# A change to a kernel

A Trainium2 kernel in Tile. Each change is traced through the code before it is run; then its result is given, and at the end why.

## The inputs

From the reference program:

~~~python
D_MODEL = 1024
BATCH = 1
SEQ = 256
DEPTH = 2
N_MIXERS = 2
N_A = (DEPTH + 1) // N_MIXERS
N_B = DEPTH // N_MIXERS
S5_WIDTH = D_MODEL
S5_GROUP = 16
S5_GROUPS = S5_WIDTH // S5_GROUP
S5_STATE = 64
S5_CHUNK = 128
S5_DT_MIN = 1e-3
S5_DT_MAX = 1e-1
N_HEADS = 8
HEAD_DIM = D_MODEL // N_HEADS
ATTN_WIDTH = N_HEADS * HEAD_DIM
MOBA_BLOCK = 256
MOBA_TOPK = 3
Q_BLOCK = 128
ROPE_THETA = 500000.0
ROT_DIM = HEAD_DIM // 4
D_FF = 2816
MACARON_WEIGHT = 0.5
EPS = 1e-6
kernel_name = 'hybrid_s5_moba_macaron'
_drawn_inputs = setup_inputs
def setup_inputs(seed: int = 0) -> dict:
    key = jax.random.key(seed)
    ks = jax.random.split(key, 24)
    f32 = jnp.float32
    nrm = lambda k, shape, scale: jax.random.normal(k, shape, f32) * scale
    x = nrm(ks[0], (BATCH, SEQ, D_MODEL), 1.0)
    ffn_norm = 1.0 + nrm(ks[1], (DEPTH, 2, D_MODEL), 0.02)
    ffn_w_gate = nrm(ks[2], (DEPTH, 2, D_MODEL, D_FF), D_MODEL ** -0.5)
    ffn_w_up = nrm(ks[3], (DEPTH, 2, D_MODEL, D_FF), D_MODEL ** -0.5)
    ffn_w_down = nrm(ks[4], (DEPTH, 2, D_FF, D_MODEL), D_FF ** -0.5)
    mix_norm = 1.0 + nrm(ks[5], (DEPTH, D_MODEL), 0.02)
    s5_w_in = nrm(ks[6], (N_A, D_MODEL, S5_WIDTH), D_MODEL ** -0.5)
    s5_a_re = -0.5 + nrm(ks[7], (N_A, S5_GROUPS, S5_STATE), 0.01)
    s5_a_im = math.pi * jnp.arange(S5_STATE, dtype=f32)[None, None, :] + nrm(ks[8], (N_A, S5_GROUPS, S5_STATE), 0.01)
    s5_log_dt = jax.random.uniform(ks[9], (N_A, S5_GROUPS), f32, math.log(S5_DT_MIN), math.log(S5_DT_MAX))
    s5_b_re = nrm(ks[10], (N_A, S5_GROUPS, S5_STATE, S5_GROUP), (2 * S5_GROUP) ** -0.5)
    s5_b_im = nrm(ks[11], (N_A, S5_GROUPS, S5_STATE, S5_GROUP), (2 * S5_GROUP) ** -0.5)
    s5_c_re = nrm(ks[12], (N_A, S5_GROUPS, S5_GROUP, S5_STATE), S5_STATE ** -0.5)
    s5_c_im = nrm(ks[13], (N_A, S5_GROUPS, S5_GROUP, S5_STATE), S5_STATE ** -0.5)
    s5_d = nrm(ks[14], (N_A, S5_WIDTH), 1.0)
    s5_w_glu = nrm(ks[15], (N_A, S5_WIDTH, S5_WIDTH), S5_WIDTH ** -0.5)
    s5_w_out = nrm(ks[16], (N_A, S5_WIDTH, D_MODEL), S5_WIDTH ** -0.5)
    moba_w_qkv = nrm(ks[17], (N_B, D_MODEL, 3 * ATTN_WIDTH), D_MODEL ** -0.5)
    moba_q_norm = 1.0 + nrm(ks[18], (N_B, HEAD_DIM), 0.02)
    moba_k_norm = 1.0 + nrm(ks[19], (N_B, HEAD_DIM), 0.02)
    moba_w_out = nrm(ks[20], (N_B, ATTN_WIDTH, D_MODEL), ATTN_WIDTH ** -0.5)
    return {'x': x, 'ffn_norm': ffn_norm, 'ffn_w_gate': ffn_w_gate, 'ffn_w_up': ffn_w_up,
            'ffn_w_down': ffn_w_down, 'mix_norm': mix_norm, 's5_w_in': s5_w_in,
            's5_a_re': s5_a_re, 's5_a_im': s5_a_im, 's5_log_dt': s5_log_dt,
            's5_b_re': s5_b_re, 's5_b_im': s5_b_im, 's5_c_re': s5_c_re, 's5_c_im': s5_c_im,
            's5_d': s5_d, 's5_w_glu': s5_w_glu, 's5_w_out': s5_w_out,
            'moba_w_qkv': moba_w_qkv, 'moba_q_norm': moba_q_norm, 'moba_k_norm': moba_k_norm,
            'moba_w_out': moba_w_out}
def setup_inputs(seed=0):
    import zlib
    import numpy as np
    out = dict(_drawn_inputs(seed))
    spreads = {}
    factors = {'ffn_norm': 3.451,
     'mix_norm': 5.563,
     's5_a_re': 8.0,
     's5_b_re': 2.82,
     's5_b_im': 2.855,
     's5_c_re': 2.825,
     's5_c_im': 2.855,
     'moba_q_norm': 8.0,
     'moba_k_norm': 8.0}
    for name, (base, spread) in spreads.items():
        noise = np.random.default_rng([zlib.crc32(name.encode()), seed]).standard_normal(out[name].shape)
        drawn = base * np.exp(spread * noise) if base else spread * noise
        out[name] = __import__('jax').numpy.asarray(drawn.astype(out[name].dtype))
    for name, factor in factors.items():
        out[name] = (out[name] * factor).astype(out[name].dtype)
    return out
~~~

## The kernel

This version passes the check below. Parts that the changes do not touch are left out, as marked.

~~~python
import math
from contextlib import ExitStack
import numpy as np
import concourse.bass as bass
import concourse.tile as tile
from concourse import mybir
from concourse._compat import with_exitstack
F32 = mybir.dt.float32
F32R = mybir.dt.float32r
AF = mybir.ActivationFunctionType
OP = mybir.AluOpType
AX = mybir.AxisListType
# ... lines 13 to 27 left out
class Stream:
# ... lines 29 to 84 left out
    def pump(self, n=1):
        while n > 0 and self.can() and self.old(self.halves[self.ns][0]):
            self.split()
            n -= 1
    def get(self, u, i):
        s = self.first[u] + i
        while self.ns <= s:
            assert self.can(), (s, self.ns, self.nd)
            self.split()
        return self.hl[s][:2]
    def release(self, u, i):
        s = self.first[u] + i
        self.slots.append(self.hl.pop(s)[2])
@with_exitstack
def trunk_kernel(ctx: ExitStack, tc, x, ffn_norm, ffn_w_gate, ffn_w_up, ffn_w_down, mix_norm,
# ... lines 100 to 108 left out
    sp = ctx.enter_context(tc.tile_pool(name="small", bufs=2))
    fp = ctx.enter_context(tc.tile_pool(name="ffn", bufs=2))
    pp = ctx.enter_context(tc.tile_pool(name="ps", bufs=1, space=bass.MemoryType.PSUM))
    dp = ctx.enter_context(tc.tile_pool(name="scratch", bufs=1, space=bass.MemoryType.DRAM))
    def psM():
        return pp.tile([128, 512], F32, name="pM", tag="M", bufs=2)
    def psR():
        return pp.tile([128, 512], F32, name="pR", tag="R", bufs=2)
    def psA(i):
        return pp.tile([128, 512], F32, name=f"pA{i}", tag=f"A{i}", bufs=1)
    mm = nc.tensor.matmul
    NB = 8
# ... lines 121 to 125 left out
    where = {}
    GAIN = {"f00": None, "f01": 8, "f10": 16, "f11": 24, "s5": 32, "moba": 40}
    def add(key, load, gains=None):
        where[key] = len(units)
# ... lines 130 to 132 left out
        def f(t):
            v = t.rearrange("p (k c) -> p k c", c=512)
            cs = slice(j * 256, (j + 1) * 256)
            for k in range(0, 4, step):
                if ahead:
                    ahead.pop(0)()
                r = slice(a * 512 + k * 128, a * 512 + (k + step) * 128)
                for o, w in ((0, ffn_w_gate), (256, ffn_w_up)):
                    nc.sync.dma_start(v[:, k:k + step, o:o + 256],
                                      w[l, i, r, cs].rearrange("(k p) c -> p k c", p=128))
        return f
    def ld_rows(w, r0):
        def f(t):
            nc.sync.dma_start(t.rearrange("p (k c) -> p k c", c=1024),
                              w[r0:r0 + 256, :].rearrange("(k p) c -> p k c", p=128))
        return f
    def ld_cols(w, r0, c0):
        def f(t):
            nc.sync.dma_start(t.rearrange("p (k c) -> p k c", c=512),
                              w[r0:r0 + 512, c0:c0 + 512].rearrange("(k p) c -> p k c", p=128))
# ... lines 153 to 162 left out
        for nh in range(2):
# ... lines 164 to 190 left out
    ident = cst[:, 0:128]
# ... lines 192 to 224 left out
    st = Stream(nc, units, rp, hp)
    gT = cp.tile([128, 48], F32, name="gT")
    st.gT = gT
    def gains():
        ps = psR()
        nc.tensor.transpose(ps[:, 0:32], gn, ident[0:32, 0:32])
# ... lines 231 to 234 left out
    def more_gains():
        ps = psR()
        nc.tensor.transpose(ps[:, 0:16], gm2, ident[0:16, 0:16])
        nc.vector.tensor_copy(gT[:, 32:48], ps[:, 0:16])
    X = {}
    XP = [xp]
    Rr = {}
    def rsq(o, v, n):
# ... lines 243 to 246 left out
        nc.gpsimd.tensor_scalar(e, e, -0.5, 1.5, op0=OP.mult, op1=OP.add)
# ... lines 248 to 255 left out
    def prep(t, n, ph, sq=True):
        if (ph, "x") not in X:
            X.clear()
            X[ph, "x"] = True
            X["h"], X["l"] = home(XP[0], ph)
        hh = h[t][:, n * 512:(n + 1) * 512]
        ps = psR()
        pv = ps.rearrange("p (k c) -> p k c", c=128)
        for k in range(4):
            nc.tensor.transpose(pv[:, k, :], hh[:, k * 128:(k + 1) * 128], ident)
        xh, xl = (X[p][:, n * 4:n * 4 + 4, t * 128:t * 128 + 128] for p in "hl")
        nc.scalar.activation(xh, pv, AF.Copy)
        nc.vector.tensor_tensor(xl, pv, xh.bitcast(F32), op=OP.subtract)
        if sq:
            squares(t, n)
    def squares(t, n):
# ... lines 272 to 276 left out
        if n == 1:
            v = sp.tile([128, 1], F32, name="ms", tag="ms", bufs=4)
            nc.gpsimd.tensor_tensor(v, SS[t][:, 0:1], SS[t][:, 1:2], op=OP.add)
            nc.gpsimd.tensor_scalar(v, v, 1.0 / D, EPS, op0=OP.mult, op1=OP.add)
            r = sp.tile([128, 1], F32, name="rr", tag="rr", bufs=4)
            rsq(r, v, 1)
            Rr[t] = r
    RP = [None]
    def diag_of_r():
        for t in range(2):
            Rr["diag", t] = RP[0].tile([128, 128], F32, name="rdiag", tag="rdiag", bufs=2)
            nc.vector.tensor_scalar(Rr["diag", t], ident, Rr[t], None, op0=OP.mult)
    def rows_of_r():
        ps = psR()
        for t in range(2):
            mm(ps[:, t * 128:(t + 1) * 128], ones, Rr["diag", t], start=True, stop=True)
        Rr["row"] = RP[0].tile([128, 256], F32, name="rrow", tag="rrow", bufs=1)
        nc.vector.tensor_copy(Rr["row"], ps[:, 0:256])
    def finish(t, n, acc, scale):
        hh = h[t][:, n * 512:(n + 1) * 512]
        nc.vector.scalar_tensor_tensor(hh, acc, scale, hh, op0=OP.mult, op1=OP.add)
    def boundary(nxt, parts, acc, scale, mid=None, pumps=()):
        if nxt is not None and nxt[0] == "f":
            order = [(0, 0), (1, 0), (0, 1), (1, 1)]
        else:
            order = [(0, 0), (0, 1), (1, 0), (1, 1)]
        for i in range(2):
            for part in parts[:-1]:
                part(*order[i])
            if mid is not None and i == 0:
                mid()
        for i, (t, n) in enumerate(order):
            for part in parts[-1:] if i < 2 else parts:
                part(t, n)
            finish(t, n, acc[2 * t + n], scale)
            if nxt is None:
                store(t, n)
            elif i:
                prep(*order[i - 1], nxt)
            if i in pumps:
                st.pump()
    def entry_hooks(ph):
        return {2: [lambda: prep(1, 1, ph)]}
    def mm3(o, xh, xl, wh, wl, start, stop):
        mm(o, xh, wh, start=start, stop=False)
        mm(o, xh, wl, start=False, stop=False)
        mm(o, xl, wh, start=False, stop=stop)
    def product(o, t, uA, uB, hooks, pumps=(1, 5)):
        for k in range(8):
            for f in hooks.get(k, ()):
                f()
            u = (uA, uB)[k // 4]
            wh, wl = st.get(u, (k % 4) // 2)
            c = slice((k % 2) * 512, (k % 2) * 512 + 512)
            ts = slice(t * 128, t * 128 + 128)
            mm3(o, X["h"][:, k, ts], X["l"][:, k, ts], wh[:, c], wl[:, c], k == 0, k == 7)
            if k % 2:
                if k in pumps:
                    st.pump()
                if t == 1:
                    st.release(u, (k % 4) // 2)
    def bank_mm(acc, t, n, lh, ll, u, kks, first, last, tail=1):
        for kk in kks:
            wh, wl = st.get(u, kk)
            c = slice(n * 512, n * 512 + 512)
            xh, xl = (a[:, kk, t * 128:t * 128 + 128] for a in (lh, ll))
            o, stop = acc[2 * t + n], last and kk == kks[-1]
            mm(o, xh, wh[:, c], start=first and kk == kks[0], stop=False)
            mm(o, xh, wl[:, c], start=False, stop=False)
            w = 512 // tail
            for a in range(0, 512, w):
                mm(o[:, a:a + w], xl, wh[:, n * 512 + a:n * 512 + a + w], start=False, stop=stop)
# ... lines 349 to 354 left out
    def ffn(tag, nxt, hooks, fill, to_rows, to_columns):
        V = nc.vector
        acc = [None] * 4
        AT, AC = {}, {}
        def gu(j, t, hooks):
            us = [where[tag, "g", j, a] for a in range(2)]
            ps = psM()
            ts = slice(t * 128, t * 128 + 128)
            for k in range(8):
                for fn in hooks.get(k, ()):
                    fn()
                fill(0.7)
                wh, wl = st.get(us[k // 4], (k % 4) // 2)
                c = slice((k % 2) * 512, (k % 2) * 512 + 512)
                mm3(ps, X["h"][:, k, ts], X["l"][:, k, ts], wh[:, c], wl[:, c], k == 0, k == 7)
                if k % 2:
                    if k < 7 and (j, t, k) != (L, 1, 5):
                        st.pump()
                    if t == 1:
                        st.release(us[k // 4], (k % 4) // 2)
            gated(j, t, ps)
        def gu0():
            us = [where[tag, "g", 0, a] for a in range(2)]
            pt = [psA(2 * t) for t in range(2)]
            for q in range(4):
                u = us[q // 2]
                for t in range(2):
                    for f in hooks.get((q, t), ()):
                        f()
                    ts = slice(t * 128, t * 128 + 128)
                    fill(1.4)
                    wh, wl = st.get(u, q % 2)
                    for i, (part, w) in enumerate((("h", wh), ("l", wh), ("h", wl))):
                        for k in range(2):
                            mm(pt[t], X[part][:, 2 * q + k, ts], w[:, k * 512:k * 512 + 512],
                               start=q + i + k == 0, stop=q + i + k == 6)
                st.release(u, q % 2)
            return pt
        def gated(j, t, ps, pumps=1):
            sg = fp.tile([128, 512], F32, name="sg", tag="gr", bufs=2)[:, 0:256]
            nc.scalar.activation(sg, ps[:, 0:256], AF.Silu, scale=Rr[t])
            if (j, t) != (L, 1):
                st.pump(pumps)
            AC[t] = fp.tile([128, 256], F32, name="act", bufs=2)
            V.scalar_tensor_tensor(AC[t], ps[:, 256:512], Rr[t], sg, op0=OP.mult, op1=OP.mult)
        def tr(j, t):
            if t == 0:
                AT[j] = []
                for i, n in enumerate(("ah", "al")):
                    o = AO[2 * i + j % 2]
                    a2 = fp.tile([128, 640], F32R, name=n, bufs=2)
                    AT[j].append(a2[:, o:o + 512].rearrange("p (f c) -> p f c", c=256))
            ps = psR()
            pv = ps[:, 0:256].rearrange("p (f c) -> p f c", c=128)
            a = AC.pop(t)
            for f in range(2):
                nc.tensor.transpose(pv[:, f, :], a[:, f * 128:(f + 1) * 128], ident)
            ah, al = (x[:, :, t * 128:t * 128 + 128] for x in AT[j])
            nc.scalar.activation(ah, pv, AF.Copy)
            V.tensor_tensor(al, pv, ah.bitcast(F32), op=OP.subtract)
        def dn(j, f):
            u = where[tag, "d", j]
            for t in range(2):
                for n in range(2):
                    if j == 0 and f == 0:
                        acc[2 * t + n] = psA(2 * t + n)
                    bank_mm(acc, t, n, *AT[j], u, [f], j == 0 and f == 0, False)
                    fill(0.7)
                if t == 1:
                    st.release(u, f)
                st.pump()
# ... lines 426 to 437 left out
        def part(j, f):
            return lambda t, n: bank_mm(acc, t, n, *AT[j], where[tag, "d", j], [f], False, (j, f) == (L, 1))
        boundary(nxt, [part(L - 1, 1), part(L, 0), part(L, 1)], acc, 0.5, lambda: tr(L, 1))
        st.release(where[tag, "d", L - 1], 1)
        for i in range(2):
            st.release(where[tag, "d", L], i)
    def ffn_w(tag, nxt, entry):
        V = nc.vector
        acc = [None] * 4
        AT = {}
        def gu(j, f, hooks):
            us = [where[tag, "g", j, a] for a in range(2)]
            ps = psM()
            for k in range(8):
                for fn in hooks.get(k, ()):
                    fn()
                wh, wl = st.get(us[k // 4], (k % 4) // 2)
                xh, xl = X["h"][:, k, :], X["l"][:, k, :]
                for i in range(2):
                    c = (k % 2) * 512 + i * 256 + f * 128
                    o = ps[:, i * 256:(i + 1) * 256]
                    a, b = wh[:, c:c + 128], wl[:, c:c + 128]
                    mm(o, a, xh, start=k == 0 and i == 0, stop=False, skip_group_check=True)
                    mm(o, a, xl, start=False, stop=False, skip_group_check=True)
                    mm(o, b, xh, start=False, stop=k == 7, skip_group_check=True)
                if k % 2:
                    if k < 7 and (j, f, k) not in ((0, 0, 1), (L, 1, 5)):
                        st.pump()
                    if f == 1:
                        st.release(us[k // 4], (k % 4) // 2)
            return ps
        def act(j, f, ps):
            gr = fp.tile([128, 2, 256], F32, name="gr", bufs=2)
            V.tensor_tensor(gr, ps.rearrange("p (i c) -> p i c", i=2),
                            Rr["row"][:, None, :].to_broadcast([128, 2, 256]), op=OP.mult)
            sg = fp.tile([128, 256], F32, name="sg", bufs=1)
            nc.scalar.activation(sg, gr[:, 0, :], AF.Silu)
            if (j, f) != (L, 1):
                st.pump()
            a = fp.tile([128, 256], F32, name="act", bufs=2)
            V.tensor_tensor(a, gr[:, 1, :], sg, op=OP.mult)
            if f == 0:
                AT[j] = []
                for i, n in enumerate(("ah", "al")):
                    o = AO[2 * i + j % 2]
                    a2 = fp.tile([128, 640], F32R, name=n, bufs=2)
                    AT[j].append(a2[:, o:o + 512].rearrange("p (f c) -> p f c", c=256))
            ah, al = (x[:, f, :] for x in AT[j])
            nc.scalar.activation(ah, a, AF.Copy)
            V.tensor_tensor(al, a, ah.bitcast(F32), op=OP.subtract)
        def dn(j, f):
            u = where[tag, "d", j]
            for t in range(2):
                for n in range(2):
                    if j == 0 and f == 0:
                        acc[2 * t + n] = psA(2 * t + n)
                    bank_mm(acc, t, n, *AT[j], u, [f], j == 0 and f == 0, False, 2 if t + n == 2 else 1)
                if t == 1:
                    st.release(u, f)
                st.pump()
        L = NJ - 1
        for j in range(NJ):
            if j == 0:
                hooks = {}
                for k, fn in zip((0, 0, 2, 3, 4), (lambda: None, lambda: None, diag_of_r, lambda: warm(AF.Silu), rows_of_r)):
                    hooks.setdefault(k, []).append(fn)
                p0 = gu(0, 0, entry)
                hooks[4].append(lambda: act(0, 0, p0))
                p1 = gu(0, 1, hooks)
# ... lines 507 to 513 left out
        def part(j, f):
            return lambda t, n: bank_mm(acc, t, n, *AT[j], where[tag, "d", j], [f], False, (j, f) == (L, 1))
        boundary(nxt, [part(L - 1, 1), part(L, 0), part(L, 1)], acc, 0.5)
        st.release(where[tag, "d", L - 1], 1)
        for i in range(2):
            st.release(where[tag, "d", L], i)
    def tables(tp):
        V, P = nc.vector, nc.gpsimd
# ... lines 522 to 525 left out
        def ts(o, a, s1, s2, op0, op1, eng=V):
# ... lines 527 to 531 left out
        TT = T("tt", 2, 4, 4, 2, 16)
# ... lines 533 to 555 left out
        ps = psR()
        nc.tensor.transpose(ps[:, 0:32], scn[:, 0, :], ident[0:32, 0:32])
        nc.tensor.transpose(ps[:, 32:64], scn[:, 1, :], ident[0:32, 0:32])
        nc.tensor.transpose(ps[:, 64:96], dtb.rearrange("q g p -> q (g p)"), ident[0:32, 0:32])
# ... lines 560 to 562 left out
        i2 = ident[0:32, 0:32].rearrange("p (g n) -> p g n", g=2)
        V.reduce_sum(gm, i2, axis=AX.X)
        i16 = tp.tile([32, 16], F32, name="i16")
        P.tensor_tensor(i16, i2[:, 0], i2[:, 1], op=OP.add)
# ... lines 567 to 572 left out
        nc.scalar.activation(rho, are, AF.Exp, scale=4.0)
        yield
        ps = psR()
        nc.tensor.transpose(ps[0:32, 0:32], dnat, ident[0:32, 0:32])
# ... lines 577 to 586 left out
        def e_init(hf):
            qs = slice(16 * hf, 16 * hf + 16)
# ... lines 589 to 592 left out
        def e_step(m, q0=0, nq=16, part=None):
# ... lines 594 to 600 left out
            if part != 0:
                tt(o[:, 0], u[:, 0], v[:, 1], OP.subtract)
                tt(o[:, 1], u[:, 1], v[:, 0], OP.add)
# ... lines 604 to 610 left out
        pt(den, e0, e1, OP.add)
        pt(aim, ai, dt, OP.mult)
        pts(q, aim, 1.0 / TWO_PI, OP.mult, MAGIC, OP.add)
        pts(q, q, MAGIC, OP.subtract)
# ... lines 615 to 617 left out
        for k, c in enumerate((c1, c2, c3)):
            pts(e0, q, c, OP.mult)
            pt(y, y if k else aim, e0, OP.subtract)
        pts(y, y, 0.5, OP.mult)
        pt(y2, y, y, OP.mult)
        for k, n in enumerate(range(15, 1, -2)):
            if k:
                pt(sc, sc, cf7[:, k, :, None].to_broadcast([128, 2, 32]), OP.add)
# ... lines 626 to 628 left out
        pts(sc, sc, 1.0, OP.add)
        pt(sn, sn, y, OP.mult)
        rden = T("rden", 32)
        def dbl(s_o, c_o, s_i, c_i):
# ... lines 633 to 635 left out
            pts(c_o, e1, -2.0, OP.mult, 1.0, OP.add)
# ... lines 637 to 646 left out
        def cm(o, x, y):
            pt(u2, lt[:, :, :, x], lt[:, None, 0, :, y].to_broadcast([128, 2, 32]), OP.mult)
            pt(w2, lt[:, :, :, x], lt[:, None, 1, :, y].to_broadcast([128, 2, 32]), OP.mult)
            pt(lt[:, 0, :, o], u2[:, 0], w2[:, 1], OP.subtract)
            pt(lt[:, 1, :, o], u2[:, 1], w2[:, 0], OP.add)
# ... lines 652 to 655 left out
        pts(y, lr, -1.0, OP.add)
        pt(e0, y, ar, OP.mult)
        pt(e1, li, ai, OP.mult)
        pt(e0, e0, e1, OP.add)
# ... lines 660 to 662 left out
        pt(e0, e0, e1, OP.subtract)
# ... lines 664 to 683 left out
        def b_all(k):
# ... lines 685 to 688 left out
            else:
                u, v = (z.rearrange("p (i b x) -> p i b x", b=8, i=2) for z in (z0, z1))
                o = cb.rearrange("p b m i q n -> p b m i (q n)")[:, :, 1]
                tt(o[:, :, 0], u[:, 0], v[:, 1], OP.subtract)
                tt(o[:, :, 1], u[:, 1], v[:, 0], OP.subtract)
        def c_tr(i, a):
            ps = psR()
            for b in range(4):
                nc.tensor.transpose(ps[0:64, b * 128:(b + 1) * 128], cn[:, i, 4 * a + b, :], ident)
            pv = ps[0:64].rearrange("p (b q g n) -> p b q g n", b=4, g=2, n=16)
            for g in range(2):
                nc.scalar.activation(cb[g * 64:(g + 1) * 64, 4 * a:4 * a + 4, 0, i], pv[:, :, :, g, :], AF.Copy)
        HALF = [slice(0, 64), slice(64, 128)]
# ... lines 702 to 706 left out
        def sums(b, i):
# ... lines 708 to 713 left out
            tt(ZC[b][:, :, i, :, 16:80], x, y, (OP.subtract, OP.add)[i])
        def spread(b):
            d_diag(b)
            tv, mv = (o.rearrange("p i q s g n -> p (i q) s g n") for o in (TT, MPs[b % 2]))
            zv = ZC[b].rearrange("p m i q (s n) -> p m (i q) s n", n=16)
            for g, r in enumerate(HALF):
                nc.scalar.activation(tv[r, :, :, g, :], zv[r, 0, :, 1:5], AF.Copy)
                nc.scalar.activation(mv[r, :, :, g, :], zv[r, 1, :, 1:5], AF.Copy)
# ... lines 722 to 724 left out
        def t1_tab(b, i):
            t1 = tp.tile([128, 4, 128], F32, name="t1", tag="n0", bufs=2)
            ps = psR()
            for q4 in range(4):
                nc.tensor.transpose(ps[:, q4 * 128:(q4 + 1) * 128],
                                    MPs[b % 2][:, i, q4].rearrange("p s g n -> p (s g n)"), ident)
            nc.scalar.activation(t1.rearrange("p q c -> p (q c)"), ps, AF.Copy)
            nc.gpsimd.dma_start(dA[b][:, i * 512:(i + 1) * 512], t1.rearrange("p q c -> p (q c)"))
# ... lines 733 to 737 left out
        def t3_tab(b):
            t3 = t3s[b % 2]
            ps = psR()
            zc = ZC.pop(b)
            pk = ps[0:32, 0:256].rearrange("p (q t c) -> p q t c", q=4, c=16)
            for qq in range(4):
                for i in range(2):
                    mm(ps[0:32, qq * 64:(qq + 1) * 64], MPs[b % 2][:, i, qq, 3].rearrange("p g n -> p (g n)"),
                       zc[:, 0, i, qq, 0:64], start=qq == 0 and i == 0, stop=False, skip_group_check=True)
            mm(pk[:, :, 0, :], ident[0:32, 0:32], DG.pop(b), start=False, stop=True, skip_group_check=True)
            tv = t3.rearrange("p q t (g c) -> p q t g c", c=16)
            for s in range(4):
                for g in range(2):
                    nc.scalar.activation(tv[32 * s:32 * s + 32, :, s:4, g, :], pk[:, :, 0:4 - s, :], AF.Identity,
                                         scale=gm[:, g:g + 1])
            nc.gpsimd.dma_start(dB[b][:, 1024:1536], t3.rearrange("p q t c -> p (q t c)"))
        work = []
        def add_e(hf, b=None):
            at = E_AT
            for i, (c, f) in enumerate(((0.6, (e_init, hf)), (0.5, (e_step, 1)), (0.6, (e_step, 2)), (0.8, (e_step, 4)),
                         (1.4, (e_step, 8)), (1.3, (e_step, 16, 0, 16, 0)), (0.9, (e_step, 16, 0, 16, 1)),
                         (1.3, (e_step, 32, 0, 8, 0)), (0.9, (e_step, 32, 0, 8, 1)),
                         (1.3, (e_step, 32, 8, 8, 0)), (0.9, (e_step, 32, 8, 8, 1)), (0.0, (e_store, hf)))):
                if b is not None and i == 3:
                    add_spread(b)
                work.append((c, at, f, (), -4))
        def add_spread(b):
            work.append((0.0, B_AT, (spread, b), [(t3_tab, b), (t1_tab, b, 0), (t1_tab, b, 1)], 3 * (b - 1)))
        add_e(0)
        for k, w in enumerate((1.2, 1.2, 1.4)):
            work.append((w, B_AT, (b_all, k), (), -4))
        for b in range(NB):
            for w, f in ((1.2, (muls, b, 0)), (None, b - 1), (1.2, (muls, b, 1)), (0.7, (sums, b, 0)), (0.7, (sums, b, 1))):
                if w is not None:
                    work.append((w, B_AT, f, (), 0))
                elif b:
                    add_spread(b - 1)
        add_e(1, NB - 1)
        later = [(C_AT + 1.4 * k, c_tr) + divmod(k, 2) for k in range(4)]
        done = [-4]
        dma = list(zip(LOADS, loads))
        credit, then = 0.0, slot[0]
        while work or later or dma:
            now = slot[0]
            credit, then = min(credit + DENSE * (now - then), 1.5), now
            while dma and dma[0][0] <= now:
                dma.pop(0)[1]()
            if later and later[0][0] <= now:
                f = later.pop(0)
                f[1](*f[2:])
                done[0] += 1
            while work and work[0][1] <= now and credit >= work[0][0] and done[0] >= work[0][4]:
                w, _, f, pe, _ = work.pop(0)
                f[0](*f[1:])
                credit -= w
                t = max([now + LAG] + [a[0] + PACE for a in later])
                later += [(t + PACE * k,) + a for k, a in enumerate(pe)]
# ... lines 795 to 808 stand in the diff
        nc.sync.dma_start(TE[b], dE[b // 4].rearrange("p (i q c) -> p i q c", i=2, c=65)[:, :, (b % 4) * 4:(b % 4) * 4 + 4])
    def ld_b(b):
        TB[b] = LP[0].tile([128, 1536], F32, name="TB", bufs=3)
        nc.sync.dma_start(TB[b], dB[b])
    def s5(nxt, entry):
        V, P = nc.vector, nc.gpsimd
# ... lines 815 to 845 stand in the diff
            pv = [wp.tile([128, 2, 4, 64], F32, name=f"pv{i}", bufs=1) for i in range(2)]
            zi = wp.tile([128, 2, 4, 65], F32, name="zi", bufs=1)
            zo = wp.tile([128, 2, 4, 65], F32, name="zo", bufs=2)
            hr = wp.tile([128, 2, 4, 64], F32, name="hr", bufs=2)
            def bc(a, lo):
                return a[:, :, :, lo:lo + 64].to_broadcast([128, 2, 4, 64])
# ... lines 852 to 859 stand in the diff
                                     zi[:, i].rearrange("p q c -> p (q c)"), 0.0, op0=OP.mult, op1=OP.add)
            z = zo[:, :, :, 0:64]
            P.tensor_tensor(pv[0], z, bc(ec, 0), op=OP.mult)
            P.tensor_tensor(pv[1], z, bc(es, 0), op=OP.mult)
# ... lines 864 to 876 stand in the diff
                ld_e(b + 2)
        def y_out(b):
            tb = TB.pop(b)
            v2 = tb[:, 0:1024].rearrange("p (i q c) -> p i q c", i=2, c=128)
# ... lines 881 to 910 stand in the diff
                for i in range(4):
                    acc[i] = psA(i)
            gh, gl = GT["h"][:, b, :], GT["l"][:, b, :]
            wh, wl = st.get(u, b % 2)
            for o in os:
                d = acc[o // 2][:, (o % 2) * 256:(o % 2) * 256 + 256]
                c = slice(o * 128, o * 128 + 128)
                mm(d, wh[:, c], gh, start=b == 0 and o % 2 == 0, stop=False, skip_group_check=True)
                mm(d, wh[:, c], gl, start=False, stop=False, skip_group_check=True)
# ... lines 920 to 926 stand in the diff
            nc.scalar.activation(sg, acc[i].rearrange("p (a c) -> p a c", a=2), AF.Sigmoid)
            g = gf[i]
            V.tensor_tensor(g, g, sg, op=OP.mult)
            gh, gl = (GT[p][:, 2 * i:2 * i + 2, :] for p in "hl")
            V.tensor_copy(gh, g)
            V.tensor_tensor(gl, g, gh.bitcast(F32), op=OP.subtract)
        def so(b, t, n, last=False):
            u = where["so", b]
            if b == 0:
# ... lines 936 to 967 stand in the diff
            gate(i)
        for b in range(2):
            for t in range(2):
                for n in range(2):
                    so(b, t, n)
                if t == 1:
                    for i in range(2):
                        st.release(where["so", b], i)
                st.pump(2 - b * t)
        boundary(nxt, [lambda t, n: so(2, t, n), lambda t, n: so(3, t, n, True)], acc, 1.0, pumps=(1, 2))
        for b in (2, 3):
            for i in range(2):
                st.release(where["so", b], i)
        XP[0] = xp
    def moba(nxt):
        V, P = nc.vector, nc.gpsimd
        SCL = 128 ** -0.5
        with tc.tile_pool(name="moba", bufs=1) as wp:
            gq = wp.tile([128, 2, 128], F32, name="gq")
            for i, g in enumerate((moba_q_norm, moba_k_norm)):
                nc.sync.dma_start(gq[:, i, :], bass.AP(tensor=g.tensor, offset=g.offset,
                                                       ap=[[0, 128], [1, 128]]))
            vs = [wp.tile([128, D], F32, name=f"vs{t}") for t in range(2)]
            oa = wp.tile([128, 4224], F32R, name="oa")
            oh, ol = (oa[:, OO + 2048 * i:OO + 2048 * i + 2048].rearrange("p (k c) -> p k c", c=256)
                      for i in range(2))
            qkT, QS, QN, SC, PR, PT = {}, {}, {}, {}, {}, {}
            def chunk(kind, hh, t, hooks):
                uA, uB = where[kind, hh, 0], where[kind, hh, 1]
                ps = psM()
                product(ps, t, uA, uB, hooks)
                if kind == "v":
                    nc.scalar.activation(vs[t][:, hh * 512:(hh + 1) * 512], ps, AF.Identity, scale=Rr[t])
                    return
                qs = fp.tile([128, 512], F32, name="qs", tag="gr", bufs=2)
                nc.scalar.activation(qs, ps, AF.Identity, scale=Rr[t])
                ss = wp.tile([128, 4], F32, name="qss", bufs=2)
                sq = wp.tile([128, 128], F32, name="qsq", bufs=1)
                for i in range(4):
                    nc.scalar.activation(sq, qs[:, i * 128:(i + 1) * 128], AF.Square, accum_out=ss[:, i:i + 1])
                P.tensor_scalar(ss, ss, 1.0 / 128, EPS, op0=OP.mult, op1=OP.add)
                rs = wp.tile([128, 4], F32, name="qrs", bufs=2)
                rsq(rs, ss, 4)
                QS[kind, hh, t] = (qs, rs)
            def rope(kind, hh, t):
                qs, rs = QS.pop((kind, hh, t))
                qn = wp.tile([128, 4, 128], F32, name="qn", bufs=2)
# ... lines 1015 to 1021 left out
                m = [wp.tile([128, 4, 16], F32, name=f"rp{i}", bufs=1) for i in range(4)]
# ... lines 1023 to 1026 left out
                V.tensor_tensor(x1, m[0], m[1], op=OP.subtract)
                V.tensor_tensor(x2, m[2], m[3], op=OP.add)
                QN[kind, hh, t] = qn
            def qk_tr(kind, hh, t):
                if t == 0:
                    qkT[kind, hh] = wp.tile([128, 4, 256], F32, name=kind + "T", bufs=2)
                qn = QN.pop((kind, hh, t))
                ps = psR()
                pv = ps.rearrange("p (i c) -> p i c", c=128)
                for i in range(4):
                    nc.tensor.transpose(pv[:, i, :], qn[:, i, :], ident)
                nc.scalar.activation(qkT[kind, hh][:, :, t * 128:(t + 1) * 128], pv, AF.Copy)
            def scores(hd):
                hh, i = divmod(hd, 4)
                q, k = qkT["q", hh], qkT["k", hh]
                ps = psA(i)
                mm(ps[:, 0:128], q[:, i, 0:128], k[:, i, 0:128], start=True, stop=True)
                mm(ps[:, 128:384], q[:, i, 128:256], k[:, i, 0:256], start=True, stop=True)
                dv = ps.rearrange("p (a c) -> p a c", c=256)[:, :, 0:128]
                V.tensor_tensor(dv, dv, cmask[:, None, :].to_broadcast([128, 2, 128]), op=OP.add)
                mx = wp.tile([128, 2], F32, name="mx", bufs=3)
                V.reduce_max(mx[:, 0:1], ps[:, 0:128], axis=AX.X)
                V.reduce_max(mx[:, 1:2], ps[:, 128:384], axis=AX.X)
                V.tensor_scalar(mx, mx, -SCL, None, op0=OP.mult)
                SC[hd] = (ps, mx)
            def expo(hd):
                ps, mx = SC.pop(hd)
                pr = wp.tile([128, 384], F32, name="pr", bufs=4)
                sm = wp.tile([128, 2], F32, name="sm", bufs=4)
                nc.scalar.activation(pr[:, 0:128], ps[:, 0:128], AF.Exp, bias=mx[:, 0:1], scale=SCL,
                                     accum_out=sm[:, 0:1])
                nc.scalar.activation(pr[:, 128:384], ps[:, 128:384], AF.Exp, bias=mx[:, 1:2], scale=SCL,
# ... lines 1059 to 1065 left out
            def p_tr(hd):
                pr, _ = PR.pop(hd)
                ps = psR()
                for i in range(3):
                    nc.tensor.transpose(ps[:, i * 128:(i + 1) * 128], pr[:, i * 128:(i + 1) * 128], ident)
                PT[hd] = wp.tile([128, 384], F32, name="pT", bufs=7)
                nc.scalar.activation(PT[hd], ps[:, 0:384], AF.Copy)
            def p_v(hd):
                p = PT.pop(hd)
                ps = psR()
                c = slice(hd * 128, hd * 128 + 128)
                mm(ps[:, 0:256], vs[0][:, c], p[:, 0:256], start=True, stop=False)
                mm(ps[:, 128:256], vs[1][:, c], p[:, 256:384], start=False, stop=True)
                nc.scalar.activation(oh[:, hd, :], ps[:, 0:256], AF.Copy)
                V.tensor_tensor(ol[:, hd, :], ps[:, 0:256], oh[:, hd, :].bitcast(F32), op=OP.subtract)
            plan = {}
            def at(slot, fn, *a):
                plan.setdefault(divmod(slot, 4), []).append(lambda: fn(*a))
# ... lines 1084 to 1093 left out
            for i, (kind, hh, t) in enumerate(prods):
                hooks = {2 * s + 1: plan.get((i, s), []) for s in range(4)}
                if i == 0:
                    hooks.update(entry_hooks("moba"))
                chunk(kind, hh, t, hooks)
            acc = [None] * 4
            def mo(b, t, n, last=False):
                u = where["mo", b]
                if b == 0:
                    acc[2 * t + n] = psA(2 * t + n)
                bank_mm(acc, t, n, oh[:, 2 * b:2 * b + 2, :], ol[:, 2 * b:2 * b + 2, :], u, [0, 1], b == 0, last)
            for b in range(2):
                for t in range(2):
                    for n in range(2):
                        mo(b, t, n)
                    if t == 1:
                        for i in range(2):
                            st.release(where["mo", b], i)
                    for fn in plan.get((12, 2 * b + t), []):
# ... lines 1113 to 1115 left out
                    st.pump(2)
            boundary(nxt, [lambda t, n: mo(2, t, n), lambda t, n: mo(3, t, n, True)], acc, 1.0)
            for b in (2, 3):
                for i in range(2):
                    st.release(where["mo", b], i)
    pre = []
    tab = tables(tabp) if "s5" in phases else iter(())
# ... lines 1123 to 1127 left out
    st.clock = clock
    for u in range(RAW):
        st.issued[u] = -100.0
    def fill(dt):
# ... lines 1132 to 1134 left out
        while extra and slot[0] > extra[0][0]:
            extra.pop(0)[1]()
    def quarter(q, mid=lambda: None):
        if not X:
            X[phases[0], "x"] = True
            X["h"], X["l"] = home(XP[0], phases[0])
        pv = [psA(1 + 2 * k)[:, 0:256] for k in range(2)]
        for k in range(2):
            for t in range(2):
                c = (2 * q + k) * 128
                nc.tensor.transpose(pv[k][:, t * 128:(t + 1) * 128].rearrange("p (s i) -> p i s", s=4),
                                    xn[t][:, c:c + 128], ident)
            if k == 0:
                mid()
        for k in range(2):
            g = gT[:, 2 * q + k:2 * q + k + 1]
            xh, xl = (X[p][:, 2 * q + k, :] for p in "hl")
            nc.scalar.activation(xh, pv[k], AF.Identity, scale=g)
            nc.vector.scalar_tensor_tensor(xl, pv[k], g, xh.bitcast(F32), op0=OP.mult, op1=OP.subtract)
    def busy(n):
        ps = psR()
        for _ in range(n):
            mm(ps[:, 0:128], ones, ones, start=True, stop=True)
    ss4 = sp.tile([128, 2, 2], F32, name="ss4", tag="ss4", bufs=1)
    v2, rn, r2 = (sp.tile([128, 2], F32, name=n, tag=n, bufs=1) for n in ("ms2", "rn2", "rr2"))
# ... lines 1160 to 1163 left out
    def factors():
        nc.gpsimd.tensor_tensor(v2, ss4[:, :, 0], ss4[:, :, 1], op=OP.add)
        nc.gpsimd.tensor_scalar(v2, v2, 1.0 / D, EPS, op0=OP.mult, op1=OP.add)
        rsq(rn, v2, 2)
        st.slots.append(HB - 1)
    def to_rows():
        ps = psR()
        nc.tensor.transpose(ps[0:2, 0:128], rn, ident)
        rT.append(sp.tile([128, 256], F32, name="rT", tag="sq", bufs=1)[0:2, 0:128])
        nc.vector.tensor_copy(rT[0].rearrange("p (s i) -> p s i", s=4), ps[0:2, 0:128].rearrange("p (i s) -> p s i", s=4))
    def to_columns():
        ps = psR()
        nc.tensor.transpose(ps[:, 0:2], rT[0], ident[0:2, 0:2])
        nc.vector.tensor_copy(r2, ps[:, 0:2])
        for t in range(2):
            Rr[t] = r2[:, t:t + 1]
# ... lines 1180 to 1182 left out
    ps = psR()
    for a in ("h",) * 4 + ("l",) * 7:
        mm(ps[:, 0:256], X[a][:, 1, 0:128], X["h"][:, 1, :], start=True, stop=True)
    st.pump()
    next(tab, None)
    square(0, 0)
    first = {(0, 1): [st.pump, lambda: next(tab, None), lambda: quarter(1), lambda: square(1, 0)],
             (1, 0): [lambda: next(tab, None), lambda: quarter(2), st.pump, lambda: square(0, 1)],
             (1, 1): pre,
             (2, 0): [lambda: quarter(3), st.pump, lambda: square(1, 1), factors],
             (3, 0): [st.pump], (3, 1): [st.pump, lambda: warm(AF.Silu)]}
    for i, ph in enumerate(phases):
        nxt = phases[i + 1] if i + 1 < len(phases) else None
        if ph[0] == "f":
            if i:
                with tc.tile_pool(name="rows", bufs=1) as RP[0]:
                    ffn_w(ph, nxt, entry_hooks(ph))
            else:
                ffn(ph, nxt, first, fill, to_rows, to_columns)
            if i and phases[i - 1] == "s5":
                xstack.close()
        else:
            if ph == "s5":
# ... lines 1206 to 1208 left out
                s5(nxt, i > 0)
            else:
                moba(nxt)
def host_consts():
# ... lines 1213 to 1216 left out
    c[:, 128:256] = np.where(pos[None, :] <= pos[:, None], 0.0, NEG).astype(np.float32)
# ... lines 1218 to 1246 left out
~~~

## The check

Each version is built for the chip and then run in the instruction-level simulator with its race detector on. The run must end, and the outputs must be finite and agree with the reference within bounds. A version can fail by a data race, a semaphore race, a deadlock, NaN or inf, wrong values, a read of memory that it has not written, or a refusal by the build. The simulator fills memory that was never written with NaN and refuses most reads of bytes that still belong to an earlier tile. Tile gives a tile its slot at its first write; tiles of one tag take their slots in the order in which the code first writes them, while other ready work may be reordered; a deadlock over slots is found when the kernel is built.

## Change 1, to the kernel above

~~~diff
--- before.py
+++ after.py
@@ -795,14 +795,15 @@
             yield
         tstack.close()
         LP.append(lstack.enter_context(tc.tile_pool(name="load", bufs=3)))
-        for b in range(3):
+        for b in range(4):
             ld_a(b)
-            ld_e(b)
+            if b < 3:
+                ld_e(b)
         for b in range(3):
             ld_b(b)
     LP, TA, TE, TB = [], {}, {}, {}
     def ld_a(b):
-        TA[b] = LP[0].tile([128, 1024], F32, name="TA", bufs=3)
+        TA[b] = LP[0].tile([128, 1024], F32, name="TA", bufs=4)
         nc.sync.dma_start(TA[b], dA[b])
     def ld_e(b):
         TE[b] = LP[0].tile([128, 2, 4, 65], F32, name="TE", bufs=3)
@@ -815,31 +816,59 @@
         wstack = ExitStack()
         wp = wstack.enter_context(tc.tile_pool(name="s5", bufs=1))
         S, H = {}, {}
-        GT, GS = {}, {}
+        GT, YG = {}, {}
         acc = [None] * 4
         U = wp.tile([128, 32, 2, 32], F32, name="U")
         gf = [fp.tile([128, 640], F32, name="gf", tag=("ah", "al")[i // 2], bufs=2)[:, 0:512]
               .rearrange("p (f c) -> p f c", c=256) for i in range(4)]
-        def w_in(nh, t, hooks, pumps=(1, 5)):
-            uA, uB = where["win", nh, 0], where["win", nh, 1]
+        def w_in(c0, w, t, hooks, pumps=(1, 5)):
+            nh, cc = divmod(c0, 512)
+            us = [where["win", nh, a] for a in range(2)]
             ps = psM()
-            product(ps, t, uA, uB, hooks, pumps)
-            us = wp.tile([128, 512], F32, name="us", bufs=1)
-            nc.scalar.activation(us, ps, AF.Identity, scale=Rr[t])
-            V.transpose(U[:, nh * 16:(nh + 1) * 16, t, :], us.rearrange("p (q c) -> p q c", c=32))
-        def t1(b):
-            tv = TA.pop(b).rearrange("p (i q c) -> p i q c", i=2, c=128)
-            ps = psA(b) if b < 4 else psM()
+            ts = slice(t * 128, t * 128 + 128)
+            for k in range(8):
+                for f in hooks.get(k, ()):
+                    f()
+                wh, wl = st.get(us[k // 4], (k % 4) // 2)
+                c = slice((k % 2) * 512 + cc, (k % 2) * 512 + cc + w)
+                mm3(ps[:, 0:w], X["h"][:, k, ts], X["l"][:, k, ts], wh[:, c], wl[:, c], k == 0, k == 7)
+                if k % 2:
+                    if t == 1 and cc + w == 512:
+                        st.release(us[k // 4], (k % 4) // 2)
+                    if k in pumps:
+                        st.pump()
+            un = wp.tile([128, 512], F32, name="un", bufs=1)[:, 0:w]
+            nc.scalar.activation(un, ps[:, 0:w], AF.Identity, scale=Rr[t])
+            V.transpose(U[:, c0 // 32:(c0 + w) // 32, t, :], un.rearrange("p (q c) -> p q c", c=32))
+        def t1h(b0, half):
+            bs = (b0, b0 + 1)
+            if half == 0:
+                for b in bs:
+                    S[b] = psA(b) if b < 4 else psM()
+            tv = [TA[b].rearrange("p (i q c) -> p i q c", i=2, c=128) for b in bs]
             for i in range(2):
                 for q in range(4):
                     c = i * 256 + q * 64
-                    mm(ps[:, c:c + 64], tv[:, i, q, :], U[:, 4 * b + q, :, :], start=True, stop=True)
-            S[b] = ps
+                    for j in range(4):
+                        x, g = (j + half) % 2, (j + j // 2) % 2
+                        r = half ^ x
+                        mm(S[bs[x]][g * 64:g * 64 + 64, c:c + 64], tv[x][r * 64:r * 64 + 64, i, q, g * 64:g * 64 + 64],
+                           U[r * 64:r * 64 + 64, 4 * bs[x] + q, :, :], start=half + i + q == 0, stop=half == 1,
+                           skip_group_check=True)
+            if half == 0:
+                order = wp.tile([64, 8], F32, name="order", bufs=2)
+                nc.scalar.activation(order, S[bs[1]][0:64].rearrange("p (x c) -> p x c", c=64)[:, :, 0], AF.Copy)
+            else:
+                for b in bs:
+                    del TA[b]
+                for b in bs:
+                    if b + 4 < NB:
+                        ld_a(b + 4)
         def rot(b):
             sv = S.pop(b).rearrange("p (i q c) -> p i q c", i=2, c=64)
             e = TE.pop(b)
             ec, es = (e[:, None, i] for i in range(2))
-            rh = wp.tile([128, 4, 65], F32, name="rh", bufs=2)
+            rh = wp.tile([128, 4, 65], F32, name="rh", bufs=1)
             V.memset(rh[:, :, 0:1], 0.0)
             nc.scalar.activation(rh[:, :, 1:65], rho[:, 4 * b:4 * b + 4, None].to_broadcast([128, 4, 64]), AF.Copy)
             wv = [fp.tile([128, 2, 4, 64], F32, name=f"wv{i}", tag="gr", bufs=2) for i in range(2)]
@@ -852,8 +881,8 @@
             V.memset(zi[:, :, :, 0:1], 0.0)
             V.tensor_tensor(wv[0], sv, bc(ec, 1), op=OP.mult)
             V.tensor_tensor(wv[1], sv, bc(es, 1), op=OP.mult)
-            V.tensor_tensor(zi[:, 0, :, 1:65], wv[0][:, 0], wv[1][:, 1], op=OP.subtract)
-            V.tensor_tensor(zi[:, 1, :, 1:65], wv[0][:, 1], wv[1][:, 0], op=OP.add)
+            V.scalar_tensor_tensor(zi[:, 0, :, 1:65], wv[0][:, 0], 1.0, wv[1][:, 1], op0=OP.mult, op1=OP.subtract)
+            V.scalar_tensor_tensor(zi[:, 1, :, 1:65], wv[0][:, 1], 1.0, wv[1][:, 0], op0=OP.mult, op1=OP.add)
             for i in range(2):
                 V.tensor_tensor_scan(zo[:, i].rearrange("p q c -> p (q c)"),
                                      rh.rearrange("p q c -> p (q c)"),
@@ -864,13 +893,6 @@
             P.tensor_tensor(hr[:, 0], pv[0][:, 0], pv[1][:, 1], op=OP.add)
             P.tensor_tensor(hr[:, 1], pv[0][:, 1], pv[1][:, 0], op=OP.subtract)
             H[b] = hr
-        def t1ld(b):
-            t1(b)
-            if b + 3 < NB:
-                ld_a(b + 3)
-        def t1rot(b):
-            t1ld(b)
-            rot_ld(b)
         def rot_ld(b):
             rot(b)
             if 0 < b < NB - 2:
@@ -881,30 +903,27 @@
             v3 = tb[:, 1024:1536].rearrange("p (q c) -> p q c", c=128)
             ps = psR()
             hr = H.pop(b)
-            for q in range(4):
-                o = ps[:, q * 64:(q + 1) * 64]
-                mm(o, v3[:, q, :], U[:, 4 * b + q, :, :], start=True, stop=False)
-                mm(o, v2[:, 0, q, :], hr[:, 0, q, :], start=False, stop=False)
-                mm(o, v2[:, 1, q, :], hr[:, 1, q, :], start=False, stop=True)
+            for t in range(2):
+                for x in range(3):
+                    for q in range(4):
+                        u, v = ((U[:, 4 * b + q, t, :], v3[:, q, :]) if x == 0 else
+                                (hr[:, x - 1, q, t * 32:t * 32 + 32], v2[:, x - 1, q, :]))
+                        mm(ps[q * 32:q * 32 + 32, t * 128:t * 128 + 128], u, v, start=x == 0, stop=x == 2,
+                           skip_group_check=True)
             if b + 3 < NB:
                 ld_b(b + 3)
-            yg = wp.tile([128, 4, 2, 32], F32, name="yg", bufs=1)
-            nc.scalar.activation(yg.rearrange("p q t c -> p (q t c)"), ps[:, 0:256], AF.Gelu_apprx_tanh)
-            gs = wp.tile([128, 2, 4, 32], F32, name="gs", bufs=2)
-            for t in range(2):
-                V.transpose(gs[:, t], yg[:, :, t, :])
-            GS[b] = gs
-        def g_tr(b):
-            ps = psR()
-            gs = GS.pop(b)
+            yg = fp.tile([128, 256], F32, name="yg", tag="act", bufs=2)
+            nc.scalar.activation(yg, ps[:, 0:256], AF.Gelu_apprx_tanh)
+            YG[b] = yg
+        def g_parts(b):
+            yg = YG.pop(b)
             if b == 0:
                 GT["h"], GT["l"] = home(xp, "g")
-            for t in range(2):
-                nc.tensor.transpose(ps[:, t * 128:(t + 1) * 128], gs[:, t].rearrange("p q c -> p (q c)"),
-                                    ident)
-            nc.scalar.activation(GT["h"][:, b, :], ps[:, 0:256], AF.Copy)
-            V.tensor_tensor(GT["l"][:, b, :], ps[:, 0:256], GT["h"][:, b, :].bitcast(F32), op=OP.subtract)
-            nc.scalar.activation(gf[b // 2][:, b % 2, :], ps[:, 0:256], AF.Copy)
+            g = gf[b // 2][:, b % 2, :]
+            V.transpose(g, yg)
+            nc.scalar.activation(GT["h"][:, b, :], g, AF.Copy)
+            V.scalar_tensor_tensor(GT["l"][:, b, :], g, 1.0, GT["h"][:, b, :].bitcast(F32),
+                                   op0=OP.mult, op1=OP.subtract)
         def glu(b, os=range(8)):
             u = where["glu", b // 2]
             if b == 0:
@@ -920,7 +939,7 @@
                 mm(d, wl[:, c], gh, start=False, stop=b == NB - 1, skip_group_check=True)
                 if o == 7:
                     st.release(u, b % 2)
-                if o == 3 and b < 5 or o == 7 and b in (3, 4) or o == 5 and b == 4:
+                if (b, o) in GP:
                     st.pump()
         def gate(i):
             sg = fp.tile([128, 2, 256], F32, name="sg", tag="gr", bufs=2)
@@ -936,32 +955,49 @@
                 acc[2 * t + n] = psA(2 * t + n)
             gh, gl = (GT[p][:, 2 * b:2 * b + 2, :] for p in "hl")
             bank_mm(acc, t, n, gh, gl, u, [0, 1], b == 0, last)
-        w_in(0, 0, entry_hooks("s5") if entry else {})
-        w_in(0, 1, {})
-        w_in(1, 0, {3: [lambda: t1rot(0)], 5: [lambda: t1rot(1)]})
-        w_in(1, 1, {1: [lambda: t1rot(2)], 4: [lambda: t1ld(3)]}, ())
+        GP = {(b, o) for b in range(6) for o in (3,)}
+        w_in(0, 256, 0, entry_hooks("s5") if entry else {}, ())
+        w_in(0, 256, 1, {}, ())
+        w_in(256, 256, 0, {5: [lambda: t1h(0, 0)], 7: [lambda: t1h(0, 1)]}, ())
+        w_in(256, 256, 1, {1: [lambda: rot_ld(0)]}, (5,))
+        w_in(512, 512, 0, {4: [lambda: t1h(2, 0)], 5: [lambda: t1h(2, 1), lambda: rot_ld(1)]}, (3, 7))
+        w_in(512, 512, 1, {1: [lambda: rot_ld(2)], 4: [lambda: y_out(0)], 6: [lambda: g_parts(0)]}, (3,))
         rot_ld(3)
-        y_out(0)
         y_out(1)
-        t1ld(4)
-        g_tr(0)
+        g_parts(1)
+        glu(0, range(2))
+        t1h(4, 0)
+        glu(0, range(2, 8))
+        t1h(4, 1)
         rot_ld(4)
         y_out(2)
-        g_tr(1)
-        t1rot(5)
-        for b in range(3, NB):
-            y_out(b)
-            glu(b - 3)
-            if b + 3 < NB:
-                t1rot(b + 3)
-            g_tr(b - 1)
+        g_parts(2)
+        glu(1)
+        rot_ld(5)
+        y_out(3)
+        g_parts(3)
+        glu(2, range(4))
+        t1h(6, 0)
+        glu(2, range(4, 8))
+        t1h(6, 1)
+        rot_ld(6)
+        y_out(4)
+        g_parts(4)
+        glu(3)
+        rot_ld(7)
+        y_out(5)
+        g_parts(5)
+        glu(4)
+        y_out(6)
+        g_parts(6)
+        glu(5)
+        y_out(7)
+        g_parts(7)
         wstack.close()
         lstack.close()
         XP[0] = xstack.enter_context(tc.tile_pool(name="xt2", bufs=1))
-        g_tr(7)
         st.pump(2)
         warm(AF.Sigmoid)
-        glu(5)
         for i in range(4):
             glu(6, (2 * i, 2 * i + 1))
             glu(7, (2 * i, 2 * i + 1))
~~~

### Trace

1. The hunks, in order.
- Hunk 1: `ld_a` is preloaded for b = 0..3, `ld_e` still for 0..2; tag TA goes to `bufs=4`.
- Hunk 2: `w_in` takes a column range (c0, w). `t1h` replaces `t1`, writing 64×64 tiles into `S[b]` (A0..A3, then tag M), with a small `order` copy after half 0. `rh` drops to `bufs=1`.
- Hunk 3: the `zi` lines become `scalar_tensor_tensor` with scalar 1.0.
- Hunk 4: `t1ld` and `t1rot` go.
- Hunk 5: `y_out` swaps operands and writes 32-partition column tiles of one R bank. `yg` moves to fp tag "act". `g_parts` replaces `g_tr`.
- Hunks 6 and 7: the pump set `GP` and a new call order.

2. `w_in`. The calls cover columns 0-255 (t = 0, 1), 256-511 (t = 0, 1) and 512-1023 (t = 0, 1). For c0 = 256, `cc` = 256 and the weight slice is 256:512 or 768:1024, inside each 512-wide k block. Release needs `t == 1 and cc + w == 512`, true for calls 4 and 6 only, so each half is released once, after its last use. U groups 0-7 are complete after call 2, 8-15 after call 4, 16-31 after call 6. `t1h(0,·)` in call 3 reads groups 0-7, `t1h(2,·)` in call 5 reads 8-15, `t1h(4,·)` comes after call 6. Every read has a writer.

3. Coverage in `t1h`. The tuple (x, g, r) per j is:
- half 0: (0,0,0), (1,1,1), (0,1,0), (1,0,1);
- half 1: (1,0,0), (0,1,1), (1,1,0), (0,0,1).
Block b0 gets rows 0-63 in half 0 and rows 64-127 in half 1; block b1 the reverse. Each (block, g) receives both row halves, so the sum equals the old K = 128 product. Operands start at partition 0 or 64, both inputs at `r*64`, the output at `g*64`, as a tile position requires.

4. Accumulation bits in `t1h`. `start=half + i + q == 0` is set on the four matmuls of half 0, i = q = 0. The Trainium skill, "PSUM — Partial Sum Buffer", states that a first matmul clears the bits of the whole bank over the quadrants it writes. The g = 0 write clears quadrants 0-1 and the g = 1 write clears 2-3, so neither disturbs the other. The rest of half 0 overwrites disjoint columns with clear bits, and half 1 adds. No other start lands on these banks in between: `w_in` uses an M bank, `glu` uses A banks while S[4..7] are in M.

5. Do two row tiles write one bank unordered? Within half 0, bank b0 gets only r = 0 and bank b1 only r = 1. In half 1 the rows swap, so each bank is written by a second row tile. The same page says different row tiles must be kept apart by software, since they collide in one bank × quadrant. The `order` copy reads `S[bs[1]][0:64]` after half 0.
- The last matmul of half 0 is j = 3, onto b1 partitions 0-63, column 448. `order` reads columns 0, 64, ..., 448, so it waits on that matmul.
- The first matmul of half 1 is j = 0, onto b1 partitions 0-63, column 0, which `order` read, so it waits on the copy.
- The Trainium skill, "TensorE: Matmul & The Clock Gate", states that matmuls start and end in program order. All of half 0 has then ended before any of half 1 starts, bank b0 included.
For b0 the order is only transitive, through queue order and that one wait. It also needs Tile to keep the written PE order across the two S tiles. Writes of half 1 to b0, if moved ahead of j = 0, would lose the guard. This is a possible fault, not a certain one.

6. Does `order` collide with TensorE? Between the halves the PE runs `w_in` into M or `glu` into A banks, never S[b1]. In call 5 the halves sit at k = 4 and k = 5 with three matmuls between them, which stalls but stays ordered. The later j = 2 write to b1 partitions 64-127 follows j = 0 in the queue.

7. M slots (`bufs=2`). `t1h(4,0)` takes both, after call 6's bank is read into `un` and call 5's earlier. `rot_ld(4)` and `rot_ld(5)` free them before `t1h(6,0)`. A0..A3: `rot_ld(3)` precedes `glu(0, range(2))`, which allocates all four `acc`. The first writes follow the release of S[0..3]. No cycle forms.

8. Load slots. TA has four: 0-3 preloaded, 4 and 5 issued after `t1h(0,1)`, 6 and 7 after `t1h(2,1)`, each before its use. TE: `rot_ld(b)` loads b+2 for b = 1..5, giving 3..7; `ld_e(3)` follows the pops of 0 and 1. TB is unchanged in count. `hr` has two slots: rot 0, rot 1, then rot 2 at k = 1 of call 6, while `y_out(0)` frees hr 0 at k = 4. The write of hr 2 is the last GpSimd step of rot 2, and `y_out(0)` needs only hr 0, U, TB and an R bank, so the wait resolves. Rot 3 needs hr 1, freed by `y_out(1)` on the PE, which needs nothing from rot 3. `pv` has one slot, so rot 3's `pv` write waits for hr 2, which is reachable.

9. `y_out` values. Formerly the output was v.T·u, [128, 64] per q, and `V.transpose` swapped 32×32 blocks. Now u.T·v gives [32, 128] at partitions 32q, columns 128t: partition (q, c), free (t, s, m), equal to the old `gs`. The old PE transpose then gave partition (s... transposed) in full: old `yg` had partition (s, m), free (q, t, c); the block transpose gave `gs` partition (s, c), free (q, m); the full transpose gave partition (q, m), free (t, s, c). So the new `yg` is not the old `gs`; it has partition (q, c), free (t, s, m). Its block transpose gives partition (q, m), free (t, s, c), which matches the old result.

10. `y_out` flags. For t = 0 the starts at x = 0 clear one quadrant each, and x = 1, 2 add. The t = 1 starts clear bits only after t = 0 is complete, and the data stay. All use K = 128, one row tile, with column tiles at 0, 32, 64, 96. The M = 32 stationaries `U[:, ., t, :]` and the `hr` slices are contiguous.

11. `g_parts` writes `gf` by an SBUF-to-SBUF block transpose before ScalarE and VectorE read it. `home(xp, "g")` is now called inside call 6 at k = 6, while k = 6, 7 still read `X`. The body of `home` is left out, so whether GT gets storage apart from X cannot be settled. Tag "act" alternates `y_out` and `g_parts`, within two slots.

12. Pumps change, but `st.get` splits on demand under `assert self.can()`; `can` is left out. The nh = 0 halves are held longer, four at once as before. Space: TA grows by 4096 bytes; `yg` (1024), `gs` (2048) and one `rh` (1040) leave, `order` adds 64. They sit in different pools and the net is near zero.

13. Weighing. Values, coverage and slots close on the printed lines. The riskiest new access is the half-1 write by a second row tile into S[b0], closed by the `order` copy together with matmul order; a bank conflict remains possible if that order is not kept or not credited. The earlier `home(xp, "g")` and the stream slots rest on unseen lines. No fault is certain, so the forecast is a pass, with a PSUM conflict as the likeliest alternative.

Verdict before the run: it passes the check (chance of passing: 62 in 100).

### Result

The version read memory that it had not written, or went out of bounds.

~~~text
RuntimeError: Attempt to read data for psum tensor pA0_2976 (id: 113) accessed memory that's potentially conflicting with
  - pA0_2930 (line 118, id: 110)
~~~

## Trying a fix

The message reports a read through pA0_2976 of PSUM bytes that may still belong to pA0_2930, both made on line 118, in `psA`. The new call order splits block 0 into `glu(0, range(2))` and `glu(0, range(2, 8))`, but `glu` runs `acc[i] = psA(i)` whenever `b == 0`, so both calls replace all four tiles. The first call writes o = 0 and 1 into its A0 tile, likely pA0_2930. The second makes a new A0 tile, likely pA0_2976, and writes only `acc[1]` to `acc[3]`. `glu(1)` then accumulates into the new `acc[0]` with `start=False`, where no matmul of that tile has started the bank. A repair must allocate once and keep the block 0 partial sum. Limiting allocation to the call that holds o = 0 preserves the split. The other split calls, `glu(2, ...)`, `glu(6, ...)` and `glu(7, ...)`, do not allocate.

~~~diff
--- before.py
+++ after.py
@@ -927,5 +927,5 @@
         def glu(b, os=range(8)):
             u = where["glu", b // 2]
-            if b == 0:
+            if b == 0 and 0 in os:
                 for i in range(4):
                     acc[i] = psA(i)
~~~

Both block 0 calls now use one set of four tiles. Output 0 starts A0, output 1 fills its other half, and `glu(1)` adds to both. The remaining three tiles are still started by outputs 2, 4 and 6. No slot or byte is added. The remaining risk is a second fault past this point: the row-tile order in `t1h(6, 1)`, or values that the stopped run never compared. A pass is the likelier result. Chance of passing: 80 in 100.

The patched version passed the check.

The run confirms that one set of four tiles for block 0 clears the read error and that the outputs agree; the patched version was not run on a chip. The patch mends the ownership of the tiles and so quiets the check; by the code, the same matmuls with the same flags write the same banks with and without it. It gives up nothing: the split of `glu(0, ...)` around `t1h(4, 0)` stays, with no order added. The forecast's second fault did not show.

## Why change 1 failed

The rule comes from the check: it refuses most reads of bytes that still belong to an earlier tile. Before the change, `glu(b - 3)` ran block 0 once with all eight o.

A chip would likely compute the right sum (not run). Tag A0 has `bufs=1`, and nothing printed writes that bank in between. The Trainium skill, "PSUM — Partial Sum Buffer", states that a matmul without the first flag adds where the physical bits are set.

On a chip. Only the checker objects to this; by the code and the pages no harm to the result on a chip follows (not run).

The trace in hindsight. Step 7 went wrong: "`rot_ld(3)` precedes `glu(0, range(2))`, which allocates all four `acc`. The first writes follow the release of S[0..3]." It treated that call as the only allocation and checked only for a slot cycle. No step ran `glu(0, range(2, 8))` through the body, although `if b == 0:` is printed in the context of change 1's diff and `acc[i] = psA(i)` in the kernel. Step 13's "Values, coverage and slots close on the printed lines" is therefore false.

Step 9's first equation with the old `gs` was wrong and was corrected within that step. The byte counts of step 12 hold. The row-tile order of step 5 stands unchanged in the patched version; the simulator pass settles nothing about it on the chip.

To carry over. When one call of a helper is split into two over sub-ranges, rerun every first-trip branch such as `if b == 0:` for each part. Check that tiles which carry a sum from one part to the next are allocated once, and that a PSUM tile's first matmul has `start` set unless that tile's bytes were set to zero before it, by a memset for example.
